# A change to a kernel

A Trainium2 kernel in raw Bass. Each change is traced through the code before it is run; then its result is given, and at the end why.

## The inputs

From the reference program:

~~~python
D_MODEL = 1024
BATCH = 1
SEQ = 512
DEPTH = 1
DEC_BATCH = 8
DEC_SEQ = 1
PAST_LEN = 4096
PAGE_SIZE = 128
MIX_WIDTH = D_MODEL
LRU_WIDTH = MIX_WIDTH // 2
LRU_HEADS = 8
LRU_HEAD_DIM = LRU_WIDTH // LRU_HEADS
CONV_WIDTH = 4
LRU_C = 8.0
MLA_WIDTH = MIX_WIDTH - LRU_WIDTH
MLA_HEADS = 8
QK_NOPE_DIM = 64
QK_ROPE_DIM = 32
QK_HEAD_DIM = QK_NOPE_DIM + QK_ROPE_DIM
V_HEAD_DIM = MLA_WIDTH // MLA_HEADS
Q_LORA_RANK = 256
KV_LORA_RANK = 128
ROPE_THETA = 10000.0
ATTN_SCALE = QK_HEAD_DIM ** -0.5
D_FF = 2816
FFN_CONV_WIDTH = 3
Q_BLOCK = 128
EPS = 1e-6
IN_COLS = 2 * LRU_WIDTH + Q_LORA_RANK + KV_LORA_RANK + QK_ROPE_DIM
IN_SPLITS = (LRU_WIDTH, 2 * LRU_WIDTH, 2 * LRU_WIDTH + Q_LORA_RANK,
             2 * LRU_WIDTH + Q_LORA_RANK + KV_LORA_RANK)
kernel_name = 'hymba_rglru_mla_convffn_adaln_step'
~~~

The reference program's inputs, by name, type and shape:

~~~text
x_prompt: float32 [1, 512, 1024]
x_sample: float32 [8, 1, 1024]
cache_kv_latent: float32 [1, 320, 128, 128]
cache_k_rope: float32 [1, 320, 128, 32]
state_lru_h: float32 [1, 8, 512]
state_lru_conv: float32 [1, 8, 3, 512]
state_ffn_conv: float32 [1, 8, 2, 5632]
page_table: int32 [8, 32]
c_prompt: float32 [1, 1024]
c_sample: float32 [8, 1024]
w_ada: float32 [1, 1024, 6144]
b_ada: float32 [1, 6144]
norm1_g: float32 [1, 1024]
w_in: float32 [1, 1024, 1440]
lru_conv_w: float32 [1, 4, 512]
lru_conv_b: float32 [1, 512]
lru_w_a: float32 [1, 8, 64, 64]
lru_b_a: float32 [1, 512]
lru_w_x: float32 [1, 8, 64, 64]
lru_b_x: float32 [1, 512]
lru_lambda: float32 [1, 512]
q_lora_norm_g: float32 [1, 256]
w_uq: float32 [1, 256, 768]
q_nope_norm_g: float32 [1, 64]
q_rope_norm_g: float32 [1, 32]
kv_lora_norm_g: float32 [1, 128]
k_rope_norm_g: float32 [1, 32]
w_ukv: float32 [1, 128, 1024]
k_nope_norm_g: float32 [1, 64]
lru_out_norm_g: float32 [1, 512]
mla_out_norm_g: float32 [1, 512]
w_o: float32 [1, 1024, 1024]
norm2_g: float32 [1, 1024]
w_up: float32 [1, 1024, 5632]
ffn_conv_w: float32 [1, 3, 5632]
ffn_conv_b: float32 [1, 5632]
w_down: float32 [1, 2816, 1024]
~~~

## The kernel

This version passes the check below. Parts that the changes do not touch are left out, as marked.

~~~python
import math
from contextlib import ExitStack
import concourse.bass as bass
from concourse import mybir
F32 = mybir.dt.float32
FR = mybir.dt.float32r
I32 = mybir.dt.int32
ALU = mybir.AluOpType
ACT = mybir.ActivationFunctionType
AX = mybir.AxisListType
RMAX = bass.bass_isa.ReduceOp.max
P = 128
# ... lines 13 to 17 left out
LT = 4
LW = LT * P
HEADS = 8
NOPE, ROPE, VD = 64, 32, 64
QK = NOPE + ROPE
# ... lines 23 to 38 left out
for _name, _n in (("b_ada", 48), ("norm1_g", 8), ("lru_conv_w", 16), ("lru_conv_b", 4), ("lru_b_a", 4), ("lru_b_x", 4),
                  ("lru_lambda", 4), ("q_lora_norm_g", 2), ("kv_lora_norm_g", 1), ("lru_out_norm_g", 4),
# ... lines 41 to 46 left out
for _name, _n in (("ident", P), ("ones", P), ("blk", P), ("perm", QK), ("mask", P), ("spread", P), ("cos", T),
# ... lines 48 to 51 left out
def constants():
# ... lines 53 to 55 left out
    c[:, CC["ones"]:CC["ones"] + P] = 1.0
# ... lines 57 to 66 left out
    for j in range(4):
        for d in range(ROPE):
            c[NOPE + d, CC["spread"] + ROPE * j + d] = 1.0
# ... lines 70 to 117 left out
J_N1, J_STATE, J_PAR, J_FPAR = 19, 15, 12, 14
J_COL = [16, 18]
MOD_BLOCK = [1, 0, 2, 3, 4, 5]
# ... lines 121 to 129 stand in the diff
        slot = 3 if name[0] == "r" else n % 3
        n += name[0] != "r"
        jobs[name] = slot + 4 * used[slot]
        used[slot] += 1
    for name, slot in PREP_ORDER:
# ... lines 135 to 137 left out
J_IN, USED = number_jobs()
# ... lines 139 to 141 left out
J_WIN = {m: J_IN[f"w{n}"] for n, m in enumerate(WIN_ORDER)}
J_ROW += [J_IN[f"r{n}"] for n in range(2, 6)]
J_COL += [J_IN[f"c{n}"] for n in range(2, 6)]
J_NQ, J_NKV, J_QS, J_GR, J_WT, J_QST, J_QA, J_SPREAD, J_NLRU = [J_IN[name] for name in ("nq", "nkv", "qs", "gr", "wt", "qst", "qa", "spread", "nlru")]
J_KR = [J_IN["kr0"], J_IN["kr1"]]
J_LOUT = [J_IN[f"l{n}"] for n in range(7)]
J_Q = [J_IN[f"q{n}"] for n in range(4)]
# ... lines 149 to 197 left out
def build(nc, t):
    with ExitStack() as ctx:
# ... lines 200 to 212 left out
        hT = sb("hT", [P, KT, T])
        sq_at = -(-nc.sbuf_base // 32) * 32
        sq = sb("sq", [P, KT, T])
        rs = sb("rs", [P, T])
# ... lines 217 to 227 left out
        RW = sb("RW", [P, 12288])
        rb_at = -(-nc.sbuf_base // 32) * 32
        RB = sb("RB", [P, RB_SIZE])
# ... lines 231 to 234 left out
        ident, ones = C("ident"), C("ones")
        def pr(name, k=0, n=1, rows=(0, P)):
            return par[rows[0]:rows[1], ROWS[name] + k:ROWS[name] + k + n]
# ... lines 238 to 249 left out
        XC, TI, AA, TA, GG = [RB[:, n:n + LT * T].rearrange("p (t n) -> p t n", t=LT) for n in (2092, 4172, 6252, 9040, 11120)]
# ... lines 251 to 260 left out
        wkn = sb("wkn", [P, HEADS * NOPE])
# ... lines 262 to 265 left out
        QA = sb("QA", [P, NS, HEADS])
# ... lines 267 to 269 left out
        QBD = sb("QBD", [P, NS, 4, HEADS])
# ... lines 271 to 277 left out
        KWW = 4 * NOPE + 4
# ... lines 279 to 284 left out
        kwH, kwL = parts_at("key_weights", [P, 2, 2, KWW], rb_at + 4 * 6256)
# ... lines 286 to 300 left out
        query_sq = RW[:, 11328:12096]
        key_sq = [RW[:, 11328:11840], RB[:, 8336:8848]]
        lru_sq = hT[:, LT:KT, :]
# ... lines 304 to 354 left out
        ps = [ctx.enter_context(nc.psum_tensor(f"ps{i}", [P, 2, 512], F32)) for i in range(4)]
        psum_full = [sem(f"psum_full{i}") for i in range(4)]
        psum_free = [sem(f"psum_free{i}") for i in range(4)]
# ... lines 358 to 378 left out
        s_bdz = sem("gate_weights_cleared")
# ... lines 380 to 383 left out
        s_rs = sem("rstd_done")
# ... lines 385 to 392 left out
        s_lrud = sem("lru_dve_done")
        s_lrn = sem("recurrence_squares_added")
        s_sp = sem("softplus_done")
        s_g = sem("gelu_done")
# ... lines 397 to 399 left out
        s_mix = sem("mixed_done")
# ... lines 401 to 416 left out
        s_lat = [[sem(f"cached_latents{n}_in{e}") for e in range(2)] for n in range(2)]
# ... lines 418 to 421 left out
        s_kw = sem("key_weights_split")
        s_kwq = sem("queries_split")
# ... lines 424 to 482 left out
        def full(eng, j, lap=0):
            eng.wait_ge(psum_full[j % 4], j // 4 + 1 + lap)
        def claim(eng, j, lap=0):
            if j // 4 >= 1 or not isinstance(lap, int):
                eng.wait_ge(psum_free[j % 4], j // 4 + lap)
        def free_value(j, lap=0):
            return j // 4 + 1 + lap
# ... lines 490 to 516 left out
        def _(sp):
# ... lines 518 to 554 left out
            sp.wait_ge(s_bdz, 1)
# ... lines 556 to 572 left out
            full(sp, J_WIN[7])
            sp.dma_start(t["o_lru_conv_s"][0, :, 0:2, :], t["state_lru_conv"][0, :, 1:3, :]).then_inc(s_out, 16)
            sp.dma_start(t["o_ffn_conv_s"][0, :, 0:1, :], t["state_ffn_conv"][0, :, 1:2, :]).then_inc(s_out, 16)
            for a in range(5):
                sp.wait_ge(psum_free[(J_LOUT[a]) % 4], free_value(J_LOUT[a]))
# ... lines 578 to 581 left out
            for a in range(5, 7):
                sp.wait_ge(psum_free[(J_LOUT[a]) % 4], free_value(J_LOUT[a]))
# ... lines 584 to 611 left out
            def last_rows():
                sp.wait_ge(psum_free[J_FT % 4], free_value(J_FT))
# ... lines 614 to 625 left out
            for n in range(4):
                sp.wait_ge(psum_free[J_Y[n] % 4], free_value(J_Y[n]))
                sp.dma_start(t["o_y_p"][0, P * n:P * n + P, 0:D - P], y_tok[n][:, 0:D - P]).then_inc(s_out, 16)
            sp.wait_ge(psum_free[J_YL % 4], free_value(J_YL))
            sp.dma_start(t["o_y_p"].rearrange("b (n p) d -> p (b n) d", p=P)[:, :, D - P:D], y_last).then_inc(s_out, 16)
            sp.wait_ge(psum_free[J_YS % 4], free_value(J_YS))
# ... lines 632 to 635 left out
        def _(pool):
            nc.gpsimd.memset(BD[:, :, :, :], 0.0).then_inc(s_bdz, 1)
# ... lines 638 to 643 left out
            def in_low(n):
                pool.wait_ge(s_wihi, n + 1)
                nc.gpsimd.tensor_tensor(wiL[:, n % 2, :, :], RA[:, n % 3, :, :], wiH[:, n % 2, :, :].bitcast(F32), ALU.subtract).then_inc(s_wilo, 1)
# ... lines 647 to 654 stand in the diff
                nc.gpsimd.indirect_dma_start(dst.rearrange("p c d -> p (c d)"), None, src, bass.IndirectOffsetOnAxis(ap=rows, axis=0)).then_inc(done, 16)
            def cached_keys(e, s):
                fetch(kr_[e][:, 0:PAGES, :], ck, row_of[:, s:s + 1], s_krc[e])
            def cached_latents(e, s):
                for n in range(2):
                    fetch(lat[e][:, n * PAGES // 2:(n + 1) * PAGES // 2, :], cl, half_of[:, n, s:s + 1], s_lat[n][e])
# ... lines 661 to 674 stand in the diff
                kfree(pool, j)
                r = (NG * u + g) % 3
                nc.gpsimd.tensor_tensor(latL[:, r, :], turned[:, r, 0:4 * P], latH[:, r, :].bitcast(F32), ALU.subtract).then_inc(s_lo, 1)
            def recurrent_low(k):
# ... lines 679 to 681 left out
                nc.gpsimd.tensor_tensor(mixed_low[k], hT[:, k, :], mixed_high[k].bitcast(F32), ALU.subtract).then_inc(s_rlo, 1)
            def first_low(m):
                bfull(pool, "pv", NS - 1)
                pool.wait_ge(s_wfhi, m + 1)
                nc.gpsimd.tensor_tensor(wo_low[m], woR[m], wo_high[m].bitcast(F32), ALU.subtract).then_inc(s_wflo, 1)
            pool.wait_ge(s_mix, LT)
            for g in range(2):
                low_latents(0, g)
            for u in range(NS):
                for g in range(NG):
                    if 0 < u < NS - 1 and g == 1:
                        kfull(pool, key_job(u - 1, "t", NG - 1))
                        cached_keys((u + 1) % 2, u + 1)
# ... lines 695 to 702 left out
                    if 0 < u < NS - 1 and g == 3:
                        bfull(pool, "pv", u)
                        cached_latents((u + 1) % 2, u + 1)
            add_squares(0, KT - 1, KT + 12, 0)
            with pool.Fori(0, FT // 2) as i:
                for e in range(2):
                    for g in range(2):
                        pool.wait_ge(psum_free[(up_job(2 * e + g)) % 4], free_value(up_job(2 * e + g), i))
                        nc.gpsimd.tensor_copy(UT[:, :, bass.ds(FT * g + 2 * i + e, 1)], UU[e][:, g, NP:UW].unsqueeze(2)).then_inc(s_ut, 1)
        @block.tensor
        def _(pe):
# ... lines 714 to 716 left out
            def both(j, lhsT, src, start, stop, rows=(0, P), lap=0):
                for h in range(2):
                    last = mm(ps[j % 4][rows[0]:rows[1], h, 0:H], lhsT, src[:, h * H:(h + 1) * H], start=start, stop=stop)
                return last
            def keep_busy(scratch, n):
                for _ in range(n):
                    mm(scratch, ones, cst[:, 0:2 * P], start=True, stop=True)
            spare = ps[3][:, 1, 0:2 * P]
# ... lines 725 to 728 left out
            last.then_inc(psum_full[J_C % 4], 1)
            def turn_x(k):
                j = J_XT[k]
                claim(pe, j)
# ... lines 733 to 736 left out
                tr(flat(j)[:, NP:T], xs_tok[:, P * k:P * k + P], NS).then_inc(psum_full[j % 4], 1)
            def mod_chunk(n, q, arrived):
                j = J_ROW[n]
                if q == 0:
                    claim(pe, j)
# ... lines 742 to 747 left out
                last.then_inc(s_ada_used if q < 3 else psum_full[j % 4], 1)
            def later_chunk(c):
                mod_chunk(2 + c // 4, c % 4, (s_ada2[c % 2], 16 * (c // 2 + 1)))
            def mod_columns(n):
                j = J_COL[n]
                claim(pe, j)
                pe.wait_ge(psum_free[J_ROW[n] % 4], free_value(J_ROW[n]))
                for m in range(2):
                    last = tr(flat(j)[:, P * m:P * m + P], rows_of(n)[:, P * m:P * m + P], P)
                last.then_inc(psum_full[j % 4], 1)
            def norm_sum(j, n, base, first=0):
                claim(pe, j)
# ... lines 760 to 762 left out
                last.then_inc(psum_full[j % 4], 1)
            def added_sum(j, tile, nth):
                claim(pe, j)
                pe.wait_ge(s_nsum, nth)
                both(j, ones, sq[:, tile, :], True, True).then_inc(psum_full[j % 4], 1)
            def first_chunk(n, q):
                mod_chunk(n, q, (s_ada[q], 16 * (n + 1)))
            pe.wait_ge(psum_free[J_C % 4], free_value(J_C))
# ... lines 771 to 779 left out
            tr(flat(J_PAR)[:, 0:NROWS], par_rows[0:NROWS, 0, :], NROWS).then_inc(psum_full[J_PAR % 4], 1)
            claim(pe, J_FPAR)
            tr(flat(J_FPAR)[:, 0:88], par_rows[0:88, 1, :], 88)
            tr(flat(J_FPAR)[:, 88:176], par_rows[0:88, 2, :], 88).then_inc(psum_full[J_FPAR % 4], 1)
# ... lines 784 to 788 left out
            last.then_inc(psum_full[J_STATE % 4], 1)
# ... lines 790 to 792 left out
            both(J_N1, ones, sq[:, 0, :], True, True).then_inc(psum_full[J_N1 % 4], 1)
# ... lines 794 to 801 left out
            def three(j, wH, wL, m, srcH, srcL, k, first, final):
                for n, (w, src) in enumerate(((wH, srcH), (wH, srcL), (wL, srcH))):
                    last = both(j, w[:, m, :], src[:, k, :], first and n == 0, final and n == 2)
                return last
            def w_in(n):
                m = WIN_ORDER[n]
                j = J_WIN[m]
                claim(pe, j)
# ... lines 810 to 816 left out
                last.then_inc(psum_full[j % 4], 1)
# ... lines 818 to 825 left out
            for g in range(2):
                for k in range(LT):
                    j = J_GATE[g * LT + k]
                    claim(pe, j)
                    pe.wait_ge(s_xc, k + 1)
                    both(j, BD[:, g, k, :], XC[:, k, :], True, True).then_inc(psum_full[j % 4], 1)
            claim(pe, J_GR)
            pe.wait_ge(s_cst, 16)
            pe.wait_ge(s_gdiag, 1)
            mm(flat(J_GR)[:, 0:ROPE], ones[NOPE:QK, :], gdiag, start=True, stop=True).then_inc(psum_full[J_GR % 4], 1)
            claim(pe, J_WT)
            pe.wait_ge(s_wkn, 16)
            for h in range(HEADS):
                last = tr(flat(J_WT)[0:NOPE, P * h:P * h + P], wkn[:, NOPE * h:NOPE * h + NOPE], P)
            last.then_inc(psum_full[J_WT % 4], 1)
# ... lines 841 to 853 left out
            claim(pe, j)
            pe.wait_ge(s_sq, KT + 4)
            both(j, C("blk", QK, R)[:, NOPE:QK], sq[NOPE:QK, 3, :], True, True, R).then_inc(psum_full[j % 4], 1)
# ... lines 857 to 859 left out
            def queries(a):
                j = J_Q[a]
                claim(pe, j)
                for k in range(2):
                    for c in range(0, HEADS * QK, 512):
                        n = min(512, HEADS * QK - c)
                        last = mm(flat(j)[:, c:c + n], qlT[:, k, P * a:P * a + P], WQ[:, k, c:c + n], start=(k == 0), stop=(k == 1))
                last.then_inc(psum_full[j % 4], 1)
            def keys_and_values(a):
                j = J_KV[a]
                claim(pe, j)
                mm(flat(j)[:, 0:512], kvT[:, P * a:P * a + P], wkn[:, :], start=True, stop=True)
                mm(flat(j)[:, 512:1024], kvT[:, P * a:P * a + P], wv, start=True, stop=True).then_inc(psum_full[j % 4], 1)
            claim(pe, J_QS)
# ... lines 874 to 879 left out
            last.then_inc(psum_full[J_QS % 4], 1)
            j = J_KR[1]
            claim(pe, j)
            pe.wait_ge(s_kr, 1)
            both(j, C("perm", QK, R)[:, NOPE:QK], krT[NOPE:QK, :], True, True, R).then_inc(psum_full[j % 4], 1)
            queries(0)
            keep_busy(spare, 3)
            queries(1)
            w_in(10)
# ... lines 889 to 897 stand in the diff
            keys_and_values(1)
            claim(pe, J_QST)
            pe.wait_ge(s_qs, 1)
            for i in range(2):
                last = tr(flat(J_QST)[0:QK, P * i:P * i + P], qs[:, QK * i:QK * i + QK], P)
            last.then_inc(psum_full[J_QST % 4], 1)
            def stored_rows(a):
                j = J_LOUT[a]
                n = P if a < 4 else NS
                claim(pe, j)
                tr(flat(j)[0:n, 0:KV], kvT[:, P * a:P * a + n], P)
                mm(flat(j)[0:n, KV:KV + ROPE], krT[NOPE:QK, P * a:P * a + n], C("ident", QK, R)[:, NOPE:QK],
                   start=True, stop=True).then_inc(psum_full[j % 4], 1)
            def stored_columns(n, src, c0, w):
                j = J_LOUT[5 + n]
                claim(pe, j)
# ... lines 914 to 919 stand in the diff
            pe.wait_ge(psum_free[J_WT % 4], free_value(J_WT))
            for h in range(HEADS):
                last = mm(flat(J_QA)[:, NS * h:NS * h + NS], keyT[0:NOPE, P * h:P * h + P], gq8[:, h, :], start=True, stop=True)
            last.then_inc(psum_full[J_QA % 4], 1)
# ... lines 924 to 938 stand in the diff
            def kclaim(j):
                if j < 3:
# ... lines 941 to 994 left out
            def new_token_scores():
                bclaim("ns", 0)
                mm(bank("ns")[0:NS, 0:NS * HEADS], kvT[:, NP:T], QA[:, :, :].rearrange("p b h -> p (b h)"), start=True, stop=True)
                mm(bank("ns")[0:NS, NS * HEADS:2 * NS * HEADS], krT[NOPE:QK, NP:T], QRS[NOPE:QK, :, :].rearrange("p b h -> p (b h)"),
                   start=True, stop=True).then_inc(is_full("ns"), 1)
            def new_token_keys():
                bclaim("nk", 0)
                mm(bank("nk")[0:NS, :], kvT[:, NP:T], wkn[:, :], start=True, stop=True).then_inc(is_full("nk"), 1)
# ... lines 1003 to 1006 left out
            def spread_max(u):
                bclaim("mb", u)
                pe.wait_ge(s_am, u)
                mm(bank("mb")[:, 0:HEADS], ones[0:HEADS, :], dmax, start=True, stop=True).then_inc(is_full("mb"), 1)
            def pv(u):
# ... lines 1012 to 1014 left out
                mm(bank("pv")[:, KV:KV + HEADS], ones, pd[e], start=True, stop=True)
# ... lines 1016 to 1032 left out
            def unit(u):
                e = u % 2
                pe.wait_ge(s_kwq, 2 * (u + 1))
# ... lines 1036 to 1081 left out
            pe.wait_ge(s_kw, 4)
# ... lines 1083 to 1085 left out
            def out_products(m, k):
# ... lines 1087 to 1089 left out
                if k == KT - 1:
                    last.then_inc(psum_full[j % 4], 1)
# ... lines 1092 to 1124 left out
            last.then_inc(psum_full[j % 4], 1)
# ... lines 1126 to 1143 left out
            both(J_N2, ones, sq[:, KT - 1, :], False, True).then_inc(psum_full[J_N2 % 4], 1)
# ... lines 1145 to 1151 left out
            last.then_inc(psum_full[j % 4], 1)
            def up_products(e, g, k):
                last = three(up_job(2 * e + g), wuH, wuL, KT * g + k, hH, hL, k, k == 0, k == KT - 1)
                if k == KT - 1:
                    last.then_inc(psum_full[up_job(2 * e + g) % 4], 1)
# ... lines 1157 to 1179 left out
            def first_columns(first):
                pe.wait_ge(s_x2, KT - 1)
                for n in range(first, first + 2):
# ... lines 1183 to 1186 left out
                    last.then_inc(psum_full[j % 4], 1)
            for m in range(KT):
# ... lines 1189 to 1199 left out
                last.then_inc(psum_full[j % 4], 1)
                if m == 1:
# ... lines 1202 to 1205 left out
                    last.then_inc(psum_full[J_FT % 4], 1)
# ... lines 1207 to 1213 left out
            last.then_inc(psum_full[J_YL % 4], 1)
            tr(flat(J_YS)[0:NS, D - P:D], xT[:, KT - 1, NP:T], P).then_inc(psum_full[J_YS % 4], 1)
        @block.scalar
        def _(act):
# ... lines 1218 to 1220 left out
            def rstd(j, width, rows=(0, P), lap=0, dst=None):
                full(act, j, lap)
                dst = rs[rows[0]:rows[1], :] if dst is None else dst
                A(two(dst), halves(j, rows), ACT.Ln, bias=epsc[rows[0]:rows[1], :], scale=1.0 / width).then_inc(psum_free[j % 4], 1)
                act.wait_ge(psum_free[j % 4], free_value(j, lap))
                return A(dst, dst, ACT.Exp, scale=-0.5)
# ... lines 1227 to 1233 left out
            for k in range(KT):
                j = J_XT[k]
                act.wait_ge(psum_free[j % 4], free_value(j))
                A(sq[:, k, :], xT[:, k, :], ACT.Square).then_inc(s_sq, 1)
            def in_high(n):
                act.wait_ge(s_win[n % 3], 16 * (n // 3 + 1))
                if n >= 2:
                    full(act, J_WIN[WIN_ORDER[n - 2]])
                A(wiH[:, n % 2, :, :], RA[:, n % 3, :, :], ACT.Copy).then_inc(s_wihi, 1)
            rstd(J_N1, D).then_inc(s_rs, 1)
# ... lines 1244 to 1254 left out
            def latent(m, dst):
                j = J_WIN[m]
# ... lines 1257 to 1259 left out
                act.wait_ge(psum_free[j % 4], free_value(j))
# ... lines 1261 to 1265 left out
            for g, dst in ((0, TA), (1, TI)):
# ... lines 1267 to 1271 left out
            for k in range(LT):
                act.wait_ge(psum_free[(J_GATE[k]) % 4], free_value(J_GATE[k]))
# ... lines 1274 to 1276 left out
            for k in range(LT):
                v = st.did(A(AA[:, k, :], TA[:, k, :], ACT.Exp, bias=small[:, 32 + k:33 + k], scale=small[:, 32 + k:33 + k]))
            st.need(v)
            for k in range(LT):
                A(TA[:, k, :], TA[:, k, :], ACT.Tanh, bias=small[:, 28 + k:29 + k], scale=small[:, 28 + k:29 + k]).then_inc(s_ta, 1)
# ... lines 1282 to 1284 left out
            rstd(J_NQ, QL, dst=sq[:, 0, :]).then_inc(s_rs, 1)
            latent(11, krT[NOPE:QK, :])
            in_high(9)
            rstd(J_NKV, KV, dst=sq[:, 1, :]).then_inc(s_rs, 1)
            act.wait_ge(s_tiny, 1)
            st.did(A(sq[:, 4:8, :], TA[:, :, :], ACT.Ln, bias=1.0))
            st.seq(A(TA[:, :, :], TA[:, :, :], ACT.Ln))
            act.sem_inc(s_lru, 1)
            def gate_branch(k):
                j = J_WIN[LT + k]
                full(act, j)
                A(two(GG[:, k, :]), halves(j), ACT.Copy).then_inc(psum_free[j % 4], 1)
            gate_branch(0)
            in_high(10)
            rstd(J_KR[0], 1, (NOPE, QK), dst=sq[NOPE:QK, 2, :]).then_inc(s_rs, 1)
            act.wait_ge(s_tiny, 2)
            A(TA[:, :, :], TA[:, :, :], ACT.Exp, scale=0.5).then_inc(s_lru, 1)
            gate_branch(1)
            in_high(11)
            def prep_squares(j, dst, w):
                full(act, j)
                A(dst[:, 0:w], flat(j)[:, 0:w], ACT.Square).then_inc(s_psq, 1)
            def prep_rstd(i, w):
                r = rr[(i + 1) % 2][:, 0:w]
                act.wait_ge(s_prd, i + 1)
                st.seq(A(r, r, ACT.Ln, bias=epsc, scale=1.0 / NOPE))
                A(r, r, ACT.Exp, scale=-0.5).then_inc(s_prs, 1)
            prep_squares(J_QS, qs_sq, 2 * QK)
            prep_rstd(0, 4)
            prep_squares(J_Q[0], query_sq, HEADS * QK)
            prep_rstd(1, 2 * HEADS)
            prep_squares(J_Q[1], query_sq, HEADS * QK)
            prep_rstd(2, 2 * HEADS)
# ... lines 1318 to 1325 stand in the diff
            def lru_squares(first):
                for k in range(first, first + 2):
                    A(lru_sq[:, k, :], GG[:, k, :], ACT.Square).then_inc(s_sq, 1)
            gate_branch(3)
            for k in range(LT):
                act.wait_ge(psum_free[J_WIN[LT + k] % 4], free_value(J_WIN[LT + k]))
            A(GG[:, :, :], GG[:, :, :], ACT.Gelu_apprx_tanh).then_inc(s_g, 1)
            nc.scalar.preload_act_table_set("natural_log_exp_and_others")
            def stored_rows(a):
                j = J_LOUT[a]
                n = P if a < 4 else NS
                full(act, j)
                if a == 4:
                    A(new_lat, flat(j)[0:NS, 0:KV], ACT.Copy)
                A(otok[0:n, a, :], flat(j)[0:n, 0:KV + ROPE], ACT.Copy).then_inc(psum_free[j % 4], 1)
            def stored_columns(n, w):
# ... lines 1342 to 1354 stand in the diff
            stored_rows(0)
# ... lines 1356 to 1362 stand in the diff
            def rstd_keys(u):
                e = (u - 1) % 2
                act.wait_ge(s_sqr, KTILES * u)
# ... lines 1366 to 1393 left out
            def mixed(u):
                r = VD * (u % 2)
                bfull(act, "mix", u)
                out = hT[r:r + VD, LT + u // 2, 0:NP].rearrange("p (n q) -> p n q", n=4)
# ... lines 1398 to 1400 left out
            def unit(u):
                for g in range(NG):
# ... lines 1403 to 1406 left out
                    for n in range(GT[g]):
# ... lines 1408 to 1413 left out
                        if n == 0:
                            w = HEADS * GT[g]
                            A(srd[u % 2][:, HEADS * c:HEADS * c + w], kflat(j)[:, KWW:KWW + w], ACT.Copy)
                        A(snd[u % 2][:, HEADS * c:HEADS * c + HEADS].rearrange("p (g h) -> p g h", g=2),
                          kslot(j)[:, :, 4 * NOPE:KWW], ACT.Copy).then_inc(key_free[j % 3], 1)
# ... lines 1419 to 1446 left out
            def recurrent_high(k):
                act.wait_ge(s_mix, LT)
                A(mixed_high[k], hT[:, k, :], ACT.Copy).then_inc(s_rhi, 1)
# ... lines 1450 to 1468 left out
            act.wait_ge(psum_free[J_VP % 4], free_value(J_VP))
            for k in range(LT):
                A(sq[:, k, :], hT[:, LT + k, :], ACT.Square).then_inc(s_sq, 1)
            act.wait_ge(s_mix, LT)
            rstd(J_NMLA, LW).then_inc(s_rs, 1)
            for k in range(LT, KT):
                act.wait_ge(s_mix, k + 1)
                A(mixed_high[k], hT[:, k, :], ACT.Copy).then_inc(s_mhi, 1)
# ... lines 1477 to 1490 left out
            act.wait_ge(s_mix, 2 * LT)
            rstd(J_N2, D).then_inc(s_rs, 1)
# ... lines 1493 to 1541 left out
        def _(dve):
            V = nc.vector
            st = Steps(dve, s_dve)
            MUL, ADD, SUB = ALU.mult, ALU.add, ALU.subtract
            def copy_out(j, dst, src, ready=None):
                full(dve, j)
                V.tensor_copy(dst, src).then_inc(psum_free[j % 4], 1)
                dve.wait_ge(psum_free[j % 4], free_value(j))
            def mod_rows(n):
                full(dve, J_ROW[n])
                V.tensor_copy(rows_of(n), flat(J_ROW[n])[:, 0:256]).then_inc(psum_free[J_ROW[n] % 4], 1)
# ... lines 1553 to 1588 left out
            dve.wait_ge(psum_free[J_COL[0] % 4], free_value(J_COL[0]))
            V.scalar_tensor_tensor(gmod[:, :, :], modT[:, KT:2 * KT, :], 1.0,
                                   pr("norm1_g", 0, KT).unsqueeze(2).to_broadcast([P, KT, 9]), ADD, MUL).then_inc(s_gain, 1)
            dve.wait_ge(s_gain, 1)
            def scaled_input(k):
                V.scalar_tensor_tensor(h1[:, k, 0:NP], xT[:, k, 0:NP], gmod[:, k, 0:1], rs[:, 0:NP], MUL, MUL).then_inc(s_hp, 1)
            def input_low(k):
                dve.wait_ge(s_h, k + 1)
                V.scalar_tensor_tensor(h1L[:, k, 0:NP], h1[:, k, 0:NP], modT[:, k, 0:1], hH[:, k, 0:NP].bitcast(F32), ADD, SUB).then_inc(s_hlo, 1)
            def in_low(n):
                dve.wait_ge(s_wihi, n + 1)
                V.tensor_tensor(wiL[:, n, :, :], RA[:, n, :, :], wiH[:, n, :, :].bitcast(F32), SUB).then_inc(s_wilo, 1)
            dve.wait_ge(s_rs, 1)
# ... lines 1602 to 1612 left out
            dve.wait_ge(psum_free[J_COL[1] % 4], free_value(J_COL[1]))
# ... lines 1614 to 1616 left out
            V.tensor_tensor(h1L[:, :, NP:T], dec, hH[:, :, NP:T].bitcast(F32), SUB).then_inc(s_dec, 1)
# ... lines 1618 to 1642 left out
            V.tensor_scalar(small[:, 24:28], pr("lru_b_x", 0, 4), 0.5, None, MUL).then_inc(s_sp, 1)
            full(dve, J_WIN[0])
            pads = st.did(V.memset(XX[:, :, 0:3], 0.0))
            for k in range(LT):
# ... lines 1647 to 1649 left out
                dve.wait_ge(psum_free[j % 4], free_value(j))
# ... lines 1651 to 1675 left out
            V.tensor_scalar(gdiag, C("ident", QK, (NOPE, QK))[:, NOPE:QK], pr("gq", 0, 1, (NOPE, QK)), None, MUL).then_inc(s_gdiag, 1)
# ... lines 1677 to 1689 left out
            for k in range(LT):
                j = J_GATE[LT + k]
                dve.wait_ge(psum_free[j % 4], free_value(j))
# ... lines 1693 to 1695 left out
            V.tensor_scalar(TA[:, :, :], TA[:, :, :], 1e-18, None, ALU.max).then_inc(s_tiny, 1)
            dve.wait_ge(s_rs, 2)
            for k in range(2):
                V.scalar_tensor_tensor(qlT[:, k, 0:T], qlT[:, k, 0:T], pr("q_lora_norm_g", k), sq[:, 0, :], MUL, MUL).then_inc(s_ql, 1)
            mod_columns(3)
            dve.wait_ge(s_rs, 3)
            V.scalar_tensor_tensor(kvT[:, :], kvT[:, :], pr("kv_lora_norm_g"), sq[:, 1, :], MUL, MUL).then_inc(s_kvn, 1)
            dve.wait_ge(s_lru, 1)
            V.scalar_tensor_tensor(TA[:, :, :], TA[:, :, :], LN2, sq[:, 4:8, :], ADD, SUB).then_inc(s_tiny, 1)
            mod_rows(4)
            dve.wait_ge(s_rs, 4)
            R = (NOPE, QK)
            kr = krT[NOPE:QK, :]
            V.scalar_tensor_tensor(kr, kr, pr("gk", 0, 1, R), sq[NOPE:QK, 2, :], MUL, MUL).then_inc(s_kr, 1)
            dve.wait_ge(s_lru, 2)
            st.seq(V.memset(TA[:, :, 0:1], 1.0))
            st.seq(V.scalar_tensor_tensor(TI[:, :, :], TI[:, :, :], 0.5, TA[:, :, :], MUL, MUL))
            def scan(k):
                return st.did(V.tensor_tensor_scan(TA[:, k, 0:NP], AA[:, k, 0:NP], TI[:, k, 0:NP], 0.0, MUL, ADD))
            scan(0)
            scan(1)
            def prep_sums(i, x, heads):
                r = rr[(i + 1) % 2]
                dve.wait_ge(s_psq, i + 1)
                x = x[:, 0:heads * QK].rearrange("p (h d) -> p h d", d=QK)
                st.did(V.tensor_reduce(r[:, 0:heads], x[:, :, 0:NOPE], AX.X, ADD))
                st.seq(V.tensor_reduce(r[:, heads:2 * heads], x[:, :, NOPE:QK], AX.X, ADD))
                V.tensor_scalar(r[:, heads:2 * heads], r[:, heads:2 * heads], 2.0, None, MUL).then_inc(s_prd, 1)
# ... lines 1724 to 1741 left out
            def prep_query_tile(a):
                prep_queries(1 + a, J_Q[a], qtok[:, a, :], HEADS, a, s_qtok)
            prep_sums(0, qs_sq, 2)
# ... lines 1745 to 1749 left out
            dve.wait_ge(psum_free[j % 4], free_value(j))
            V.tensor_tensor(kr, kr, qrot[NOPE:QK, :], ADD).then_inc(s_kr, 1)
            prep_queries(0, J_QS, qs, 2, 4, s_qs)
            for a in range(2):
                prep_sums(1 + a, query_sq, HEADS)
                prep_query_tile(a)
            scan(2)
            scan(3)
            v = st.did(V.tensor_tensor(TA[:, :, NP:T], AA[:, :, NP:T], h04, MUL))
            st.need(v)
            V.tensor_tensor(TA[:, :, NP:T], TA[:, :, NP:T], TI[:, :, NP:T], ADD).then_inc(s_lrud, 1)
            dve.wait_ge(s_lrud, 1)
            dve.wait_ge(s_wkn, 16)
# ... lines 1763 to 1775 stand in the diff
            def key_sums(a):
                dve.wait_ge(s_psq, 6 + a)
                V.tensor_reduce(rr[a % 2][:, 0:HEADS], key_sq[a % 2].rearrange("p (h d) -> p h d", d=NOPE), AX.X, ADD).then_inc(s_prd, 1)
            def prep_keys(a):
                j = J_KV[a]
                dve.wait_ge(s_prs, 6 + a)
                dve.wait_ge(s_vtok, a + 1)
                V.tensor_tensor(ktok[:, a, :].rearrange("p (h d) -> p h d", d=NOPE), flat(j)[:, 0:512].rearrange("p (h d) -> p h d", d=NOPE),
# ... lines 1784 to 1793 stand in the diff
                V.tensor_scalar(gq8[:, i:HEADS:2, :], src[0:NOPE], qscale[0:NOPE, :], None, MUL).then_inc(s_qg, 1)
                V.tensor_copy(QRS[NOPE:QK, :, i:HEADS:2], src[NOPE:QK].rearrange("p g n -> p n g")).then_inc(s_qg, 1)
            dve.wait_ge(s_qg, 4)
            dve.sem_inc(psum_free[J_QST % 4], 1)
            key_sums(0)
            key_sums(1)
            prep_keys(0)
# ... lines 1801 to 1807 stand in the diff
            for n in range(4):
                rows = slice(ROPE * n, ROPE * n + ROPE)
                ins = V.tensor_copy(QBD[rows, :, n, :], src[rows, :, :])
                st.did(ins) if n < 3 else ins.then_inc(psum_free[J_SPREAD % 4], 1)
            st.need(st.n)
            dve.wait_ge(psum_free[J_SPREAD % 4], free_value(J_SPREAD))
            dve.sem_inc(s_qbd, 1)
# ... lines 1815 to 1823 stand in the diff
                e = (u - 1) % 2
                dve.wait_ge(s_drs, u)
                kfree(dve, key_job(u - 1, "k", KTILES - 1))
# ... lines 1827 to 1838 left out
            def shift(u):
                e = (u - 1) % 2
                bfull(dve, "mb", u)
                V.tensor_tensor(by_key(snd[e]), by_key(snd[e]), bank("mb")[:, 0:HEADS].unsqueeze(1).to_broadcast([P, ALLT, HEADS]), SUB).then_inc(is_free("mb"), 1)
            def prob_sums(u):
                e = (u - 1) % 2
                dve.wait_ge(s_dp, u)
                V.tensor_reduce(pd[e], snd[e].rearrange("p (c h) -> p h c", h=HEADS), AX.X, ADD).then_inc(s_pd, 1)
            def finish(u):
# ... lines 1848 to 1859 stand in the diff
                for n in blocks:
                    w, c = P * (n + 1), PPOS[n]
                    d = bank(name)[:, at + P * n:at + w]
# ... lines 1863 to 1888 left out
            def unit(u):
                for g in range(NG):
                    for n in range(GT[g]):
# ... lines 1892 to 1930 left out
                        if (g, n) == (6, 0):
                            turned_probs(u, "p3", (3,))
                        if (g, n) == (6, 3):
# ... lines 1934 to 1946 stand in the diff
            head_max(NS)
            shift(NS)
            prob_sums(NS)
            def low_part(k):
                dve.wait_ge(s_mhi, k - LT + 1)
                V.tensor_tensor(mixed_low[k], hT[:, k, :], mixed_high[k].bitcast(F32), SUB).then_inc(s_mlo, 1)
            def out_low(m):
                dve.wait_ge(s_wohi, m - 1)
                V.tensor_tensor(wo_low[m], woR[m % 3], wo_high[m].bitcast(F32), SUB).then_inc(s_wolo, 1)
# ... lines 1956 to 1962 left out
            V.tensor_copy(hT[:, LT:KT, NP:T], flat(J_VP)[:, 512:512 + LT * NS].rearrange("p (k n) -> p k n", n=NS)).then_inc(psum_free[J_VP % 4], 1)
            out_low(3)
            dve.wait_ge(s_rs, 6)
            for k in range(LT + 1):
                if k < LT:
                    V.scalar_tensor_tensor(hT[:, LT + k, :], hT[:, LT + k, :], pr("mla_out_norm_g", k), rs[:, :], MUL, MUL).then_inc(s_mix, 1)
                if k > 0:
                    low_part(LT + k - 1)
            def residual(j, m, gate, done, nth):
# ... lines 1972 to 1979 left out
                dve.wait_ge(psum_free[j % 4], free_value(j))
                V.tensor_tensor(xT[:, m, NP:T], xT[:, m, NP:T], d8[:, m, :], ADD).then_inc(done, 1)
            def up_low(c, g, nth):
                dve.wait_ge(s_whi, nth)
                V.tensor_tensor(wuL[:, KT * g:KT * g + KT, :], wup[:, c, KT * g:KT * g + KT, :],
                                wuH[:, KT * g:KT * g + KT, :].bitcast(F32), SUB).then_inc(s_wlo, 1)
# ... lines 1986 to 1993 left out
            st.seq(V.tensor_tensor(gmod[:, :, :], gmod[:, :, :], pr("norm2_g", 0, KT).unsqueeze(2).to_broadcast([P, KT, 9]), MUL))
            dve.wait_ge(s_rs, 7)
            def scaled(k):
                V.scalar_tensor_tensor(h2[:, k, 0:NP], xT[:, k, 0:NP], gmod[:, k, 0:1], rs[:, 0:NP], MUL, MUL).then_inc(s_hp, 1)
            def normed_low(k):
                dve.wait_ge(s_h, KT + k + 1)
                V.scalar_tensor_tensor(hL[:, k, 0:NP], h2[:, k, 0:NP], modT[:, 3 * KT + k, 0:1], hH[:, k, 0:NP].bitcast(F32), ADD, SUB).then_inc(s_hlo, 1)
            dec = h2[:, :, NP:T]
            scaled(0)
            st.seq(V.tensor_tensor(dec, xT[:, :, NP:T], rs[:, NP:T].unsqueeze(1).to_broadcast([P, KT, NS]), MUL))
# ... lines 2004 to 2007 left out
            V.tensor_tensor(hL[:, :, NP:T], dec, hH[:, :, NP:T].bitcast(F32), SUB).then_inc(s_dec2, 1)
# ... lines 2009 to 2017 left out
            dve.wait_ge(psum_free[J_FST % 4], free_value(J_FST))
# ... lines 2019 to 2021 left out
            def down_low(m):
                for n, (a, b) in enumerate(PIECES):
                    dve.wait_ge(s_whi, 2 * FT + 3 * m + n + 1)
                    V.tensor_tensor(wdL[m % 2][:, a:b, :], wdn[:, m % 2, a:b, :],
                                    wdH[m % 2][:, a:b, :].bitcast(F32), SUB).then_inc(s_wlo, 1)
            def mlp(i, e, left):
# ... lines 2028 to 2032 left out
                for g in range(2):
                    j = up_job(2 * e + g)
                    dve.wait_ge(psum_free[j % 4], free_value(j, i))
# ... lines 2036 to 2050 left out
                V.tensor_tensor(lo, CV[0], hi.bitcast(F32), SUB).then_inc(s_hid, 1)
# ... lines 2052 to 2101 left out
~~~

## The check

Each version is built for the chip and then run in the instruction-level simulator with its race detector on. The run must end, and the outputs must be finite and agree with the reference within bounds. A version can fail by a data race, a semaphore race, a deadlock, NaN or inf, wrong values, a read of memory that it has not written, or a refusal by the build. The simulator fills memory that was never written with NaN and refuses most reads of bytes that still belong to an earlier tile. The race detector takes semaphore waits and drains, with what follows from them, as order. Queue order serves between TensorE's matmuls and transposes, except in the row-tile case below; on another engine it does not order a compute instruction's write after an earlier compute instruction's read, whatever the distance. It also counts as data races, when nothing orders them, two engines on one PSUM bank and 32-partition quadrant, reads included; two matmuls from different row tiles of one tiling mode into one bank and quadrant; and two Pool instructions in which different Q7 cores both read or both write the same 16 partitions, the cores being counted from each operand's start partition. A wait on an engine's compute instruction covers its earlier compute instructions. Most reads of SBUF or PSUM bytes last written under another tensor's name are refused, padding included.

## Change 1, to the kernel above

~~~diff
--- before.py
+++ after.py
@@ -121,9 +121,9 @@
 WIN_ORDER = [0, 1, 2, 3, 8, 9, 10, 11, 4, 5, 6, 7]
 IN_ORDER = (["w0", "r2", "w1", "w2", "w3", "r3", "w4", "c2", "w5"] + [f"g{n}" for n in range(8)]
             + ["gr", "wt", "w6", "r4", "nq", "w7", "c3", "nkv", "w8", "kr0", "w9", "r5", "qs", "kr1", "q0", "q1", "w10", "c4",
-               "q2", "q3", "w11", "kv0", "kv1"])
-PREP_ORDER = [("c5", 3), ("qst", 3), ("kv2", 1), ("qa", 3), ("kv3", 2), ("spread", 0), ("l0", 3), ("l1", 0), ("l2", 3), ("l3", 0),
-              ("nlru", 1), ("l4", 3), ("l5", 0), ("l6", 3)]
+               "q2", "w11", "q3", "kv0", "kv1"])
+PREP_ORDER = [("c5", 3), ("qst", 3), ("nlru", 3), ("kv2", 1), ("qa", 3), ("kv3", 2), ("spread", 0), ("l0", 3), ("l1", 0),
+              ("l2", 3), ("l3", 0), ("l4", 3), ("l5", 0), ("l6", 3)]
 def number_jobs():
     used, jobs, n = [J_COL[0] // 4 + 1, J_ROW[1] // 4 + 1, J_COL[1] // 4 + 1, J_N1 // 4 + 1], {}, 1
     for name in IN_ORDER:
@@ -647,8 +647,10 @@
             pool.wait_ge(s_wilo, 2)
             for n in range(2, 12):
                 in_low(n)
-            full(pool, J_WIN[7])
-            nc.gpsimd.memset(QBD[:, :, :, :], 0.0).then_inc(s_bdz, 1)
+            pool.wait_ge(s_kw, 2)
+            for e in range(2):
+                nc.gpsimd.tensor_tensor(kwL[:, e, :, 0:4 * NOPE], wkn[:, :].rearrange("p (g n) -> p g n", g=2),
+                                        kwH[:, e, :, 0:4 * NOPE].bitcast(F32), ALU.subtract).then_inc(s_kw, 1)
             cl = t["cache_kv_latent"].rearrange("l n (r k) d -> (l n r) (k d)", r=8)
             ck = t["cache_k_rope"].rearrange("l n (r k) d -> (l n r) (k d)", r=4)
             def fetch(dst, src, rows, done):
@@ -661,14 +663,16 @@
             full(pool, J_ROW[5])
             full(pool, J_WIN[7])
             pool.wait_ge(s_row, 3)
-            for n in range(2):
-                cached_keys(n, n)
-                cached_latents(n, n)
+            cached_keys(0, 0)
+            cached_latents(0, 0)
+            nc.gpsimd.memset(QBD[:, :, :, :], 0.0).then_inc(s_bdz, 1)
             for k in range(1, LT):
                 pool.wait_ge(s_sq, KT + 4 + k + 1)
                 if k > 1:
                     pool.wait_ge(s_lrn, k - 1)
                 nc.gpsimd.tensor_tensor(lru_sq[:, 0, :], lru_sq[:, 0, :], lru_sq[:, k, :], ALU.add).then_inc(s_lrn, 1)
+            cached_keys(1, 1)
+            cached_latents(1, 1)
             def low_latents(u, g):
                 j = key_job(u, "t", g)
                 pool.wait_ge(s_tT, NG * u + g + 1)
@@ -889,9 +893,9 @@
             later_chunk(14)
             mod_columns(4)
             queries(2)
-            queries(3)
             w_in(11)
             later_chunk(15)
+            queries(3)
             pe.wait_ge(s_kvn, 1)
             keys_and_values(0)
             mod_columns(5)
@@ -914,6 +918,9 @@
                 for k in range(LT):
                     last = tr(flat(j)[0:w, P * k:P * k + P], src[:, k, c0:c0 + w], P)
                 last.then_inc(psum_full[j % 4], 1)
+            claim(pe, J_NLRU)
+            pe.wait_ge(s_lrn, LT - 1)
+            both(J_NLRU, ones, lru_sq[:, 0, :], True, True).then_inc(psum_full[J_NLRU % 4], 1)
             keys_and_values(2)
             claim(pe, J_QA)
             pe.wait_ge(s_qg, 4)
@@ -924,15 +931,9 @@
             keys_and_values(3)
             claim(pe, J_SPREAD)
             mm(flat(J_SPREAD)[:, 0:NS * HEADS], C("spread", P, R), QRS[NOPE:QK, :, :], start=True, stop=True).then_inc(psum_full[J_SPREAD % 4], 1)
-            keep_busy(spare, 3)
             pe.wait_ge(s_kr, 2)
-            for a in range(4):
+            for a in range(5):
                 stored_rows(a)
-                keep_busy(spare, 1)
-            claim(pe, J_NLRU)
-            pe.wait_ge(s_lrn, LT - 1)
-            both(J_NLRU, ones, lru_sq[:, 0, :], True, True).then_inc(psum_full[J_NLRU % 4], 1)
-            stored_rows(4)
             pe.wait_ge(s_lrud, 1)
             stored_columns(0, TA, NP - 1, 9)
             stored_columns(1, XX, NP, 11)
@@ -1318,8 +1319,6 @@
             gate_branch(2)
             prep_squares(J_Q[2], query_sq, HEADS * QK)
             prep_rstd(3, 2 * HEADS)
-            prep_squares(J_Q[3], query_sq, HEADS * QK)
-            prep_rstd(4, 2 * HEADS)
             def key_squares(a):
                 prep_squares(J_KV[a], key_sq[a % 2], 512)
                 A(vtok[:, a, :], flat(J_KV[a])[:, 512:1024], ACT.Copy).then_inc(s_vtok, 1)
@@ -1342,13 +1341,16 @@
                 j = J_LOUT[5 + n]
                 full(act, j)
                 A(lout[0:w, n, :], flat(j)[0:w, 0:LW], ACT.Copy).then_inc(psum_free[j % 4], 1)
+            prep_squares(J_Q[3], query_sq, HEADS * QK)
+            act.wait_ge(s_lrud, 2)
+            lru_squares(0)
+            prep_rstd(4, 2 * HEADS)
+            lru_squares(2)
             key_squares(0)
             key_squares(1)
-            act.wait_ge(s_lrud, 2)
-            lru_squares(0)
             prep_rstd(5, HEADS)
-            lru_squares(2)
             prep_rstd(6, HEADS)
+            rstd(J_NLRU, LW).then_inc(s_rs, 1)
             key_squares(2)
             key_squares(3)
             prep_rstd(7, HEADS)
@@ -1356,7 +1358,6 @@
             prep_rstd(8, HEADS)
             for a in range(1, 4):
                 stored_rows(a)
-            rstd(J_NLRU, LW).then_inc(s_rs, 1)
             stored_rows(4)
             stored_columns(0, 9)
             stored_columns(1, 11)
@@ -1763,13 +1764,14 @@
             wk2 = wkn[:, :].rearrange("p (g n) -> p g n", g=2)
             for e in range(2):
                 V.tensor_copy(kwH[:, e, :, 0:4 * NOPE], wk2).then_inc(s_kw, 1)
-            dve.wait_ge(s_kw, 2)
-            for e in range(2):
-                V.tensor_tensor(kwL[:, e, :, 0:4 * NOPE], wk2, kwH[:, e, :, 0:4 * NOPE].bitcast(F32), SUB).then_inc(s_kw, 1)
             mod_columns(4)
-            for a in range(2, 4):
-                prep_sums(1 + a, query_sq, HEADS)
-                prep_query_tile(a)
+            prep_sums(3, query_sq, HEADS)
+            prep_query_tile(2)
+            mod_rows(5)
+            dve.wait_ge(s_g, 1)
+            V.tensor_tensor(GG[:, :, :], TA[:, :, :], GG[:, :, :], MUL).then_inc(s_lrud, 1)
+            prep_sums(4, query_sq, HEADS)
+            prep_query_tile(3)
             dve.wait_ge(s_kr, 2)
             dve.wait_ge(s_qtok, 4)
             V.tensor_copy(headk[NOPE:QK, :], krT[NOPE:QK, 0:NP]).then_inc(s_krk, 1)
@@ -1784,10 +1786,16 @@
                                 rr[a % 2][:, 0:HEADS].unsqueeze(2).to_broadcast([P, HEADS, NOPE]), MUL).then_inc(s_ktok, 1)
                 dve.wait_ge(s_ktok, a + 1)
                 dve.sem_inc(psum_free[j % 4], 1)
-            mod_rows(5)
+            def lru_normed():
+                for k in range(LT):
+                    V.scalar_tensor_tensor(hT[:, k, :], GG[:, k, :], pr("lru_out_norm_g", k), rs[:, :], MUL, MUL).then_inc(s_mix, 1)
+            def split_queries(u):
+                e = u % 2
+                q = QA[:, u, :].rearrange("p (g h) -> p g h", g=2)
+                V.tensor_copy(kwH[:, e, :, 4 * NOPE:KWW], q).then_inc(s_kwq, 1)
+                dve.wait_ge(s_kwq, 2 * u + 1)
+                V.tensor_tensor(kwL[:, e, :, 4 * NOPE:KWW], q, kwH[:, e, :, 4 * NOPE:KWW].bitcast(F32), SUB).then_inc(s_kwq, 1)
             mod_columns(5)
-            dve.wait_ge(s_g, 1)
-            V.tensor_tensor(GG[:, :, :], TA[:, :, :], GG[:, :, :], MUL).then_inc(s_lrud, 1)
             full(dve, J_QST)
             for i in range(2):
                 src = flat(J_QST)[0:QK, P * i:P * i + P].rearrange("p (g n) -> p g n", g=4)[:, :, 0:NS]
@@ -1801,7 +1809,10 @@
             prep_keys(1)
             full(dve, J_QA)
             V.tensor_copy(QA[:, :, :].rearrange("p b h -> p h b"), flat(J_QA)[:, 0:NS * HEADS].rearrange("p (h b) -> p h b", h=HEADS)).then_inc(psum_free[J_QA % 4], 1)
+            split_queries(0)
             key_sums(2)
+            dve.wait_ge(s_rs, 5)
+            lru_normed()
             full(dve, J_SPREAD)
             dve.wait_ge(s_bdz, 2)
             src = flat(J_SPREAD)[:, 0:NS * HEADS].rearrange("p (b h) -> p b h", b=NS)
@@ -1815,9 +1826,6 @@
             key_sums(3)
             prep_keys(2)
             prep_keys(3)
-            def lru_normed():
-                for k in range(LT):
-                    V.scalar_tensor_tensor(hT[:, k, :], GG[:, k, :], pr("lru_out_norm_g", k), rs[:, :], MUL, MUL).then_inc(s_mix, 1)
             def by_key(x):
                 return x.rearrange("p (c h) -> p c h", h=HEADS)
             def scores_max(u):
@@ -1848,12 +1856,6 @@
                 bfull(dve, "pv", u)
                 st.did(V.reciprocal(DEN[:, u - 1, :], bank("pv")[:, KV:KV + HEADS]))
                 V.tensor_copy(OLR[:, u - 1, :], bank("pv")[:, 0:KV]).then_inc(is_free("pv"), 1)
-            def split_queries(u):
-                e = u % 2
-                q = QA[:, u, :].rearrange("p (g h) -> p g h", g=2)
-                V.tensor_copy(kwH[:, e, :, 4 * NOPE:KWW], q).then_inc(s_kwq, 1)
-                dve.wait_ge(s_kwq, 2 * u + 1)
-                V.tensor_tensor(kwL[:, e, :, 4 * NOPE:KWW], q, kwH[:, e, :, 4 * NOPE:KWW].bitcast(F32), SUB).then_inc(s_kwq, 1)
             def row_max(u, name, blocks):
                 bfull(dve, name, u)
                 at = 0
@@ -1934,13 +1936,10 @@
                             turned_probs(u, "p1", (1,))
                         if (g, n) == (6, 3) and u < NS - 1:
                             split_queries(u + 1)
-            split_queries(0)
             for e in range(2):
                 V.memset(snd_all[e][:, ALLT * HEADS:], 0.0).then_inc(s_tailz, 1)
             st.did(V.tensor_scalar(new_mask, ident[0:NS, 0:NS], -NEG, NEG, MUL, ADD))
             st.seq(V.memset(new_scores[:, :, :], NEG))
-            dve.wait_ge(s_rs, 5)
-            lru_normed()
             for u in range(NS):
                 unit(u)
             scores_max(NS)
~~~

### Trace

1. The hunks, in order.
   - `IN_ORDER`/`PREP_ORDER`: `w11` goes ahead of `q3`, and `nlru` moves from slot 1 to slot 3 after `qst`.
   - Pool: after `in_low`, two `kwL` subtractions replace the QBD memset and its `full(pool, J_WIN[7])`; semaphore `s_kw`.
   - Pool: the fetches for sequence 1 go after the `lru_sq` additions, and the QBD memset sits between (`s_bdz`).
   - PE: `queries(3)` goes after `later_chunk(15)`.
   - PE: the `J_NLRU` sum moves before `keys_and_values(2)`; the `keep_busy` fillers go.
   - ACT: squares of `J_Q[3]`, `lru_squares` and `rstd(J_NLRU)` are reordered.
   - DVE: the `kwL` subtractions leave; `mod_rows(5)` and the GG product move earlier.
   - DVE: `split_queries(0)` moves directly behind the QA copy; `lru_normed` goes after `key_sums(2)`.

2. Slots. With `n` starting at 1 and each non-`r` job taking `n % 3`, the tail gives q1 slot 2, w10 slot 0, c4 slot 1, q2 slot 2, w11 slot 0, q3 slot 1, kv0 slot 2, kv1 slot 0. Predecessors per slot are therefore w10→w11→kv1, c4→q3→kv2 and q2→kv0→kv3. Slot 3 runs r5→c5→qst→nlru→qa. PE issues in exactly these orders: `w_in(11)`, chunk 15, `queries(3)`, kv0, c5, kv1, qst, nlru, kv2, qa, kv3, spread. Job numbers and issue order agree.

3. Can the new ACT wait `act.wait_ge(s_lrud, 2)` close a cycle? ACT reaches it after gelu and the squares of `J_Q[3]`. DVE's second `s_lrud` increment needs `prep_sums(3)` (`s_psq` 4), `prep_query_tile(2)` (after `prep_rstd(3)`, before the wait on ACT), `mod_rows(5)` (chunk 15, now ahead of `queries(3)`) and `s_g`, which ACT has given. DVE then does `prep_sums(4)` on `s_psq` 5, already supplied. `prep_rstd(4)` follows `lru_squares(0)` on ACT. No cycle.

4. Can `rstd(J_NLRU)` block the key path? PE's claim of nlru needs QST freed; DVE does `dve.sem_inc(psum_free[J_QST % 4], 1)` ahead of `key_sums(0)`. Pool's three additions need `s_sq` up to `KT + 8`, all posted by `lru_squares(2)`, which precedes `key_squares(0)`. DVE needs `s_prs` through index 6 for `prep_keys(1)`, and `prep_rstd(6)` precedes the rstd. kv2's claim needs q3 freed by `prep_query_tile(3)`. `key_sums(2)` waits for squares issued after the rstd, and DVE's `s_rs` 5 comes later still. It advances.

5. Shared square buffer. `query_sq` is RW 11328:12096 and `key_sq[0]` is RW 11328:11840. The write for `J_Q[3]` follows `prep_rstd(3)`, which waits `s_prd` 4, so `prep_sums(3)` has read. `key_squares(0)` follows `prep_rstd(4)`, waiting `s_prd` 5. Both overwrites are ordered.

6. Pool's `kwL`. `pool.wait_ge(s_kw, 2)` can only be met by the two DVE copies into `kwH`; Pool's own two raise it to 4, and PE's `pe.wait_ge(s_kw, 4)` needs all. DVE waited on `s_wkn` 16 first, so wkn's landing reaches Pool through `s_kw`. `kwH` and `kwL` begin at RB column 6256 and take 4·2·260 = 2080 columns between them, to 8336, overlying AA (6252:8332). AA's last printed reader on DVE precedes `dve.wait_ge(s_lrud, 1)`, which precedes the `kwH` copies. SBUF float operands are legal on Pool, and no PSUM is touched.

7. Fetches for sequence 0. They wait `full(pool, J_ROW[5])` and `full(pool, J_WIN[7])`. Formerly those two also implied that `queries(3)` had read `WQ`; now they do not. Whether `kr_` or `lat` overlies `WQ` stands in left-out lines, so nothing is concluded. Moving sequence 1 later only adds order.

8. The GG product on DVE reads TA, covered by `dve.wait_ge(s_lrud, 1)`, and GG, covered by `s_g`. `lru_normed` reads GG and rs behind `dve.wait_ge(s_rs, 5)`; ACT passed `s_lrud` 2 before producing that fifth rstd, so the GG write is complete by chain.

9. The QBD memset still precedes `dve.wait_ge(s_bdz, 2)`; BD's memset gives the first count and QBD's the second. Pool proceeds to it without any need of SPREAD. Closed.

10. Now the moved `split_queries(0)`. The new sequence on DVE is:
   - `V.tensor_copy(QA[:, :, :].rearrange("p b h -> p h b"), ...).then_inc(psum_free[J_QA % 4], 1)`
   - `q = QA[:, u, :].rearrange("p (g h) -> p g h", g=2)`
   - `V.tensor_copy(kwH[:, e, :, 4 * NOPE:KWW], q).then_inc(s_kwq, 1)`
   - `dve.wait_ge(s_kwq, 2 * u + 1)`

   For u = 0, `q` is QA[:, 0, :], eight columns just written by the preceding copy. Does any wait stand between write and read? The function begins with the copy itself; its only wait comes afterwards. The QA copy increments `psum_free[J_QA % 4]`, but DVE does not wait for that value here.

11. Could queue order serve? The Trainium skill's VectorE page says that the drain does not make a same-engine read-after-write safe, and reports stale reads without a semaphore between consecutive instructions. The kernel follows this elsewhere: `copy_out` follows its own increment with `dve.wait_ge(psum_free[j % 4], free_value(j))`. The check grants queue order between TensorE's matmuls and transposes, the row-tile case apart, but not between these two Vector copies. The hazard is unclosed.

12. What closed it formerly? `split_queries(0)` came much later, after `dve.wait_ge(psum_free[J_SPREAD % 4], free_value(J_SPREAD))`, which covers earlier DVE instructions, the QA copy among them. The move took the read ahead of every such wait. The second instruction of `split_queries`, the subtraction, does stand behind `s_kwq` 1, so only the first read is bare.

13. Weighing: the queues advance without a visible cycle, and the semaphore counts hold. The `WQ` question is open but undecidable from the printed lines. The bare read of QA is met on every schedule, since no order exists between the two adjacent DVE instructions. The forecast is a data race on QA between the copy out of PSUM and the `kwH` copy in `split_queries(0)`.

Verdict before the run: it fails with a data race (chance of passing: 6 in 100).

### Result

The version failed with a data race.

~~~text
RaceCondition: Single-core race (core 0)
READ(QA) without proper synchronization with prior op WRITE(QA) which is DVE instruction #210, but this READ is only synchronized with DVE instructions through #209.
Prior Instruction I-9352 : DVE TensorCopy wait:S[psum_full3]>=13 out=[dt.float32@QA_set:[[64, 128], [1, 8], [8, 8]]] in=[dt.float32@ps3_set:[[1024, 128], [1, 64]]]  update:S[psum_free3]++1
Current Instruction I-9353 : DVE TensorCopy out=[dt.float32r@key_weights_high_51_set+256:[[1040, 128], [260, 2], [1, 4]]] in=[dt.float32@QA_set:[[64, 128], [1, 8]]]  update:S[queries_split]++1
~~~

## Trying a fix

Steps 10 to 12 found it: I-9352 is the QA copy, DVE instruction #210, raising psum_free3; I-9353 is the kwH copy of split_queries(0), synchronized only through #209. A DVE wait on J_QA's own release between them would supply the repair, keeping the moved call.

~~~diff
--- before.py
+++ after.py
@@ -1810,4 +1810,5 @@
             full(dve, J_QA)
             V.tensor_copy(QA[:, :, :].rearrange("p b h -> p h b"), flat(J_QA)[:, 0:NS * HEADS].rearrange("p (h b) -> p h b", h=HEADS)).then_inc(psum_free[J_QA % 4], 1)
+            dve.wait_ge(psum_free[J_QA % 4], free_value(J_QA))
             split_queries(0)
             key_sums(2)
~~~

The QA copy supplies the 13th increment of psum_free3, after nlru's 12th, so the wait is met by that copy and cannot block. It covers instruction #210 before the read, and the later subtraction too. The remaining risk is a fault hidden behind this one: the fetches for sequence 0 no longer follow queries(3), and the placement of WQ, kr_ and lat is in left-out lines. A pass is more likely than not. Chance of passing: 77 in 100.

The patched version passed the check.

The run confirms that waiting on the QA copy's own release cures the reported race, and that no other fault of this version shows in the check; the patched version was not run on a chip. The patch keeps the moved call and every other hunk. It gives up only the overlap of the QA copy with the `kwH` copy. The same wait at the head of `split_queries` would also close it.

## Why change 1 failed

The deciding rule, on the Trainium skill's VectorE page and in the check alike, is that on VectorE queue order does not make a same-engine read-after-write safe. Before the change the wait on SPREAD's release stood between the QA write and `split_queries(0)`.

A chip would likely be harmed: that page measured stale reads between consecutive Vector instructions on trn2. The output pattern has the head outside and the sequence inside, so in write order the values of sequence 0 come at positions 0, 8, up to 56 of 64, and the later heads come near the tail of the write. This shape was not run on a chip.

The trace in hindsight. The forecast before the first run was right, and the cause was the reported one. Step 10 decided it: it set the QA copy against the first line of `split_queries` and found the only wait to come afterwards. Step 11 supplied the rule and step 12 the lost wait.

Step 7 left open whether `kr_` or `lat` overlies `WQ`, resting on left-out lines. The patched version keeps the same waits and the same place of `queries(3)`, so the check finds no fault there; a chip run is not shown. The findings of steps 3 and 4 that no deadlock arises, and the orders argued in steps 5, 6, 8 and 9, agree with the pass, since the patched version keeps those lines.

To carry over. When a Vector read is moved up behind the Vector write of the same buffer, look for a wait on that write's own increment, or on that of a later compute instruction of the same engine, between the two; if the old place had such a wait, the move may leave it behind.
